# A change to a kernel

A Trainium2 kernel in Tile for eight cores. Each change is traced through the code before it is run; then its result is given, and at the end why.

## The inputs

From the reference program:

~~~python
D_MODEL = 1024
BATCH = 1
SEQ = 1024
DEPTH = 1
GRID_W = 64
CTX_LEN = 256
N_MIXERS = 2
N_MOD = 6
NORM_EPS = 1e-6
NA_HEADS = 16
NA_HEAD_DIM = D_MODEL // NA_HEADS
NA_WIN_H = 8
NA_WIN_W = 16
HY_FILTER_WIDTH = 64
HY_EMB_DIM = 33
HY_BANDS = (HY_EMB_DIM - 1) // 2
HY_SHORT_WIDTH = 3
HY_DECAY_TARGET = 1e-2
HY_SHORT_DECAY_PCT = 0.3
HY_LONG_DECAY_PCT = 1.5
D_FF = 2816
FFN_CONV_WIDTH = 3
kernel_name = 'hybrid_na_hyena_diffusion_block'
~~~

The reference program's inputs, by name, type and shape, before any split over the cores:

~~~text
x: bfloat16 [1, 1024, 1024]
c: bfloat16 [1, 1024]
ctx: bfloat16 [1, 256, 1024]
c_ctx: bfloat16 [1024]
l0_w_mod: bfloat16 [1024, 6144]
l0_b_mod: bfloat16 [6144]
l0_norm1: bfloat16 [1024]
l0_norm2: bfloat16 [1024]
l0_na_w_qkv: bfloat16 [1024, 3072]
l0_na_q_gain: bfloat16 [64]
l0_na_k_gain: bfloat16 [64]
l0_na_rpb: bfloat16 [16, 15, 31]
l0_na_w_o: bfloat16 [1024, 1024]
l0_ffn_w_up: bfloat16 [1024, 5632]
l0_ffn_conv_w: bfloat16 [3, 2816]
l0_ffn_conv_b: bfloat16 [2816]
l0_ffn_w_down: bfloat16 [2816, 1024]
l1_w_mod: bfloat16 [1024, 6144]
l1_b_mod: bfloat16 [6144]
l1_norm1: bfloat16 [1024]
l1_norm2: bfloat16 [1024]
l1_hy_w_in: bfloat16 [1024, 3072]
l1_hy_b_in: bfloat16 [3072]
l1_hy_short_w: bfloat16 [3, 3072]
l1_hy_short_b: bfloat16 [3072]
l1_hy_f_w1: bfloat16 [33, 64]
l1_hy_f_b1: bfloat16 [64]
l1_hy_f_w2: bfloat16 [64, 64]
l1_hy_f_b2: bfloat16 [64]
l1_hy_f_w3: bfloat16 [64, 64]
l1_hy_f_b3: bfloat16 [64]
l1_hy_f_wout: bfloat16 [64, 2048]
l1_hy_f_freq: bfloat16 [64]
l1_hy_d_bias: bfloat16 [1024]
l1_hy_w_out: bfloat16 [1024, 1024]
l1_hy_b_out: bfloat16 [1024]
l1_ffn_w_up: bfloat16 [1024, 5632]
l1_ffn_conv_w: bfloat16 [3, 2816]
l1_ffn_conv_b: bfloat16 [2816]
l1_ffn_w_down: bfloat16 [2816, 1024]
~~~

## The kernel

This version passes the check below.

~~~python
import numpy as np
import ml_dtypes
from concourse import act_sets, mybir
import concourse.bass as bass
from concourse.replica_groups import get_cc_xor_peer_info
F32 = mybir.dt.float32
BF = mybir.dt.bfloat16
H16 = mybir.dt.float16
ALU = mybir.AluOpType
AF = mybir.ActivationFunctionType
AX = mybir.AxisListType
ET = mybir.EngineType
G8 = [list(range(8))]
CORES = ("core_a", "core_b", "hbm")
D = 1024
KC0 = [0, 8, 24, 40]
NKC = [23, 31, 31, 24]
KR0 = [0, 4]
NKR = [11, 12]
MSK = {0: 0, 1: 1, 2: 1, 3: 2}
NEG = 1.0e30
EPS = 1e-6
def input_shard_spec():
    return {
        "c": (None, CORES),
        "c_ctx": (CORES,),
        "l0_w_mod": (CORES, None),
        "l0_na_rpb": (CORES, None, None),
        "l0_ffn_conv_w": (None, CORES),
        "l0_ffn_conv_b": (CORES,),
    }
def _masks():
    m = np.zeros((128, 6, 12 * 31), np.float32)
    for g in range(2):
        for q3, j in ((0, 0), (1, 1), (2, 3)):
            nk, nc_ = NKR[g], NKC[j]
            for p in range(128):
                qr = 8 * g + p // 16
                qc = 16 * j + p % 16
                r0 = min(max(qr - 4, 0), 8)
                c0 = min(max(qc - 8, 0), 48)
                kr = KR0[g] + np.arange(nk)
                kc = KC0[j] + np.arange(nc_)
                ok = ((kr >= r0) & (kr < r0 + 8))[:, None] & ((kc >= c0) & (kc < c0 + 16))[None, :]
                m[p, g * 3 + q3, : nk * nc_] = np.where(ok, 0.0, NEG).reshape(-1)
    return m.astype(ml_dtypes.bfloat16)
def kernel(tc, ins, outs):
    nc = tc.nc
    import contextlib
    with contextlib.ExitStack() as es:
        cp = es.enter_context(tc.tile_pool(name="const", bufs=1))
        wp = es.enter_context(tc.tile_pool(name="work", bufs=2))
        pp = es.enter_context(tc.tile_pool(name="psum", bufs=2, space=bass.MemoryType.PSUM))
        def T(shape, dt, name, tag=None):
            return cp.tile(shape, dt, name=name, tag=tag or name)
        es.enter_context(tc.manual_schedule(engines={ET.PE, ET.Activation, ET.DVE, ET.SP}))
        def mm_tile():
            return pp.tile([128, 512], F32, tag="mm", name="mm")
        def tpf_tile():
            return pp.tile([128, 512], F32, tag="tp", name="tpf")
        def tp_tile():
            return pp.tile([128, 1024], H16, tag="tp", name="tp")
        def s_tile():
            return pp.tile([128, 1024], F32, tag="S", name="S")
        DEP = mybir.DependencyInfo(mybir.DependencyClass.Sync, mybir.DependencyReason.DATA)
        def after(inst, other):
            tc.add_manual_dep(inst.ins, other.ins.name, DEP, reason="prefetch order")
        wm1 = T([128, 2048], BF, "wm1", "wm1")
        craw = T([128, 2], BF, "craw")
        nc.scalar.dma_start(out=wm1[:, 0:1024], in_=ins["l0_w_mod"][:, 0:1024])
        nc.scalar.dma_start(out=craw[:, 0:1], in_=ins["c"][0].unsqueeze(1))
        nc.scalar.dma_start(out=craw[:, 1:2], in_=ins["c_ctx"][:].unsqueeze(1))
        nc.scalar.dma_start(out=wm1[:, 1024:2048], in_=ins["l0_w_mod"][:, 1024:2048])
        NPAD = 155
        zt = T([1, 1240], BF, "zt")
        nc.vector.memset(zt[:, 0:NPAD], 0.0)
        nc.vector.memset(zt[:, NPAD + 930:1240], 0.0)
        tab = nc.dram_tensor("rpb_tab", [1, 1240], BF)
        pid = nc.sync.partition_id()
        xo = T([128, D], BF, "xo")
        for hf in range(2):
            nc.sync.dma_start(out=xo[hf * 64:(hf + 1) * 64, :], in_=ins["x"][0, bass.ds(pid * 64 + hf * 512, 64), :])
        wqkv = T([128, 8, 384], BF, "wqkv", "wqkv")
        wq_src = ins["l0_na_w_qkv"].rearrange("(k p) f -> p k f", p=128)
        def load_w(i):
            return nc.sync.dma_start(out=wqkv[:, :, i * 128:(i + 1) * 128], in_=wq_src[:, :, bass.ds(pid * 128 + i * 1024, 128)])
        load_w(1)
        idf_d = nc.inline_tensor(np.concatenate([np.eye(128), np.eye(128)[::-1]], axis=1).astype(np.float16), name="ident_h")
        idf = T([128, 256], H16, "idf")
        nc.sync.dma_start(out=idf[:], in_=idf_d[:])
        ident, flip = idf[:, 0:128], idf[:, 128:256]
        load_w(2)
        identb_d = nc.inline_tensor(np.eye(128).astype(ml_dtypes.bfloat16), name="ident_b")
        identb = T([128, 128], BF, "identb")
        nc.sync.dma_start(out=identb[:], in_=identb_d[:])
        vec = T([32, 128], BF, "vec")
        nc.sync.dma_start(out=vec[0:16, :], in_=ins["l0_b_mod"][0:2048].rearrange("(a b) -> a b", b=128))
        nc.sync.dma_start(out=vec[16:24, :], in_=ins["l0_norm1"][:].rearrange("(a b) -> a b", b=128))
        nc.sync.dma_start(out=vec[24:32, :], in_=ins["l0_norm2"][:].rearrange("(a b) -> a b", b=128))
        xc = T([32, D], BF, "xc")
        nc.sync.dma_start(out=xc[:], in_=ins["ctx"][0, bass.ds(pid * 32, 32), :])
        nc.sync.dma_start(out=zt[0:1, NPAD:NPAD + 930], in_=ins["l0_na_rpb"].rearrange("h a b -> (h a b)").unsqueeze(0))
        nc.sync.dma_start(out=tab[:, :], in_=zt[:])
        wz = T([128, 512], BF, "wz", "wdD")
        nc.vector.memset(wz[:], 0.0)
        wps = s_tile()
        def fill(n):
            for i in range(n):
                nc.tensor.matmul(wps[:, 0:512], wz[:, 0:128], wz[:], start=True, stop=True)
        fill(3)
        warm = T([128, 1], F32, "warm")
        nc.vector.memset(warm[:], 1.0)
        nc.scalar.add_instruction(mybir.InstLoadActFuncSet(name=nc.get_next_instruction_name(), act_func_set_id=[a.name for a in act_sets.SETS].index("natural_log_exp_and_others"), engine=ET.Activation, ins=[], outs=[]))
        nc.scalar.activation(warm[:], warm[:], AF.Ln)
        ones = T([128, 1], BF, "ones")
        nc.vector.memset(ones[:], 1.0)
        blk = T([128, 128], BF, "blk")
        nc.vector.memset(blk[:], 0.0)
        for h in range(2):
            nc.vector.memset(blk[64 * h:64 * h + 64, 64 * h:64 * h + 64], 1.0)
        mhalf = T([128, 1], F32, "mhalf")
        nc.vector.memset(mhalf[:], -0.5)
        epsc = T([128, 1], F32, "epsc")
        nc.vector.memset(epsc[:], EPS)
        gT32 = T([128, 14], F32, "gT32")
        nc.vector.memset(gT32[:], 0.0)
        vctx = T([128, 2, 2, 65], H16, "vctx")
        nc.vector.memset(vctx[:, :, :, 64:65], 1.0)
        V2 = T([128, 4, 4, 130], H16, "V2")
        nc.vector.memset(V2[:].rearrange("p i j (h d) -> p (i j h) d", d=65)[:, :, 64:65], 1.0)
        VW = T([128, 2, 4, 256], H16, "VW")
        for i in range(2):
            for j in range(4):
                nc.vector.memset(VW[:, i, j, 8 * NKC[j]:256], 0.0)
        Pst = [T([128, 640], H16, f"P{i}") for i in range(4)]
        for i in range(4):
            nc.vector.memset(Pst[i][:, 509:640], 0.0)
        Bt = {}
        Ball = T([128, 6660], BF, "Ball")
        bpos = 0
        for g in range(2):
            for q3, j in ((0, 0), (1, 1), (2, 3)):
                for h in range(2):
                    bw = 256 + NKR[g] * NKC[j]
                    Bt[g, q3, h] = Ball[:, bpos:bpos + bw]
                    bpos += bw
                    nc.vector.memset(Bt[g, q3, h][:, 0:256], 0.0)
        def rsqrt(out, in_, n):
            nc.scalar.activation(out, in_, AF.Ln, bias=epsc[0:out.shape[0], 0:1], scale=1.0 / n)
            nc.scalar.activation(out, out, AF.Exp, scale=-0.5)
        ss = T([128, 2], F32, "ss")
        sse = T([128, 1], F32, "sse")
        rstd = T([128, 2], F32, "rstd")
        ce = T([128, 2], F32, "ce")
        nc.scalar.activation(ce[:], craw[:], AF.Exp, scale=-1.0)
        nc.vector.tensor_scalar(ce[:], ce[:], 1.0, None, ALU.add)
        nc.vector.reciprocal(ce[:], ce[:])
        sc = T([128, 2], H16, "sc")
        nc.vector.tensor_tensor(sc[:], craw[:], ce[:], ALU.mult)
        fill(4)
        junk = wp.tile([128, D], BF, tag="w2", name="junk", bufs=4)
        nc.scalar.activation(junk[:, 0:512], xo[:, 0:512], AF.Square, accum_out=ss[:, 0:1])
        nc.vector.tensor_tensor_reduce(junk[:, 512:1024], xo[:, 512:1024], xo[:, 512:1024], 1.0 / D, EPS, ALU.mult, ALU.add, sse[:, 0:1])
        nc.scalar.activation(rstd[:, 0:1], ss[:, 0:1], AF.Ln, bias=sse[:, 0:1], scale=1.0 / D)
        nc.scalar.activation(rstd[:, 0:1], rstd[:, 0:1], AF.Exp, scale=-0.5)
        xh = wp.tile([128, D], H16, tag="w2", name="xh", bufs=4)
        mps = mm_tile()
        for ch in range(16):
            nc.tensor.matmul(mps[:, ch * 2:ch * 2 + 2], wm1[:, ch * 128:(ch + 1) * 128], sc[:], start=True, stop=True)
        m1 = T([128, 32], F32, "m1")
        m1all = T([128, 8, 32], F32, "m1all", "mall")
        hown = [T([128, 8, 64], H16, f"hown{i}") for i in range(2)] + [T([128, 8, 32], H16, "hown2")]
        hbig = T([128, 20 * 512], H16, "hbig", "big1")
        hall0 = [hbig[:, 2048 * e:2048 * e + 2048].rearrange("p (s f) -> p s f", s=8) for e in range(2)]
        hall = [hbig[:, 0:4096].rearrange("p (s f) -> p s f", s=8), hbig[:, 4096:8192].rearrange("p (s f) -> p s f", s=8),
                hbig[:, 8192:10240].rearrange("p (s f) -> p s f", s=8)]
        cm0 = tc.collective(replica_groups=G8, shared_outs=[m1all[:], hbig[:]], sems=5)
        cc0 = cm0.__enter__()
        def send_h(i):
            return cc0.remote_dma_broadcast_einops(hall[i], hown[i][:].rearrange("p k r -> p (k r)"), remote_sem=cc0.sems[i], repeat="R p f -> S p R f")
        def wait_h(i, n):
            cc0.wait_inc(cc0.sems[i], n, acquire=[hall[i]])
        m1done = nc.vector.tensor_copy(m1[:], mps[:, 0:32])
        n_m1 = cc0.remote_dma_broadcast_einops(m1all[:], m1[:], remote_sem=cc0.sems[3], repeat="R p f -> S p R f")
        tp = tp_tile()
        tpv = tp[:].rearrange("p (k r) -> p k r", k=8)
        n_h0 = []
        for e in range(2):
            nc.vector.tensor_scalar(xh[:, e * 512:e * 512 + 512], xo[:, e * 512:e * 512 + 512], rstd[:, 0:1], None, ALU.mult)
        for e in range(2):
            ks = slice(4 * e, 4 * e + 4)
            for k in range(4 * e, 4 * e + 4):
                nc.tensor.transpose(tp[:, k * 128:(k + 1) * 128], xh[:, k * 128:(k + 1) * 128], ident)
            nc.vector.tensor_copy(hown[0][:, ks, :], tpv[:, ks, 0:64])
            n_h0.append(cc0.remote_dma_broadcast_einops(hall0[e], hown[0][:, ks, :].rearrange("p k r -> p (k r)"), remote_sem=cc0.sems[(0, 4)[e]], repeat="R p f -> S p R f"))
        h1done = nc.vector.tensor_copy(hown[1][:], tpv[:, :, 64:128])
        n_h1 = send_h(1)
        cc0.wait_inc(cc0.sems[3], n_m1, acquire=[m1all[:]])
        m1s = T([128, 16, 2], F32, "m1s")
        nc.vector.tensor_reduce(m1s[:].rearrange("p k c -> p (k c)"), m1all[:].rearrange("p r f -> p f r"), AX.X, ALU.add)
        vps2 = pp.tile([128, 64], BF, tag="mm", name="vps2")
        nc.tensor.transpose(vps2[:, 0:32], vec[:], identb[0:32, 0:32])
        vecT = T([128, 32], F32, "vecT")
        nc.vector.tensor_copy(vecT[:], vps2[:, 0:32])
        xoT = T([128, 8, 128], BF, "xoT")
        xo_ps = pp.tile([128, 1024], BF, tag="tp", name="xops")
        for k in range(8):
            nc.tensor.transpose(xo_ps[:, k * 128:(k + 1) * 128], xo[:, k * 128:(k + 1) * 128], identb[:])
        N1, N2 = vecT[:, 16:24], vecT[:, 24:32]
        b1p = T([128, 8], F32, "b1p")
        nc.vector.tensor_scalar(b1p[:], vecT[:, 8:16], 1.0, None, ALU.add)
        after(load_w(0), h1done)
        TL = 480
        Tall = T([128, 2, TL], BF, "Tall")
        for h in range(2):
            nc.sync.dma_start(
                out=Tall[:, h, :],
                in_=bass.AP(tensor=tab, offset=NPAD + h * 465 - 132, ap=[[31, 8], [1, 16], [1, TL]]),
            )
        mk_d = nc.inline_tensor(_masks(), name="na_masks")
        mk = T([128, 6, 372], BF, "mk")
        nc.sync.dma_start(out=mk[:, 0:3, :], in_=mk_d[:, 0:3, :])
        gk = T([2, 128], BF, "gk")
        for i, nm in enumerate(("l0_na_q_gain", "l0_na_k_gain")):
            nc.sync.dma_start(out=gk[i:i + 1, :].rearrange("o (h d) -> o h d", h=2),
                              in_=ins[nm][:].unsqueeze(0).unsqueeze(0).broadcast_to([1, 2, 64]))
        cvr = T([4, 352], BF, "cvr")
        nc.sync.dma_start(out=cvr[0:3, :], in_=ins["l0_ffn_conv_w"][:, :])
        nc.sync.dma_start(out=cvr[3:4, :], in_=ins["l0_ffn_conv_b"][:].unsqueeze(0))
        identf_d = nc.inline_tensor(np.eye(64).astype(np.float32), name="ident_f")
        identf = T([64, 64], F32, "identf")
        nc.sync.dma_start(out=identf[:], in_=identf_d[:])
        A1 = T([128, 8, 2], F32, "A1")
        SH1 = T([128, 8, 2], H16, "SH1")
        nc.vector.tensor_tensor(A1[:], m1s[:, 8:16, :], b1p[:].unsqueeze(2).broadcast_to([128, 8, 2]), ALU.add)
        nc.vector.tensor_tensor(A1[:], A1[:], N1.unsqueeze(2).broadcast_to([128, 8, 2]), ALU.mult)
        nc.vector.tensor_tensor(SH1[:], m1s[:, 0:8, :], vecT[:, 0:8].unsqueeze(2).broadcast_to([128, 8, 2]), ALU.add)
        wx = T([128, 8, 384], H16, "wx")
        def scale_w(c, nact):
            cs = slice(c * 128, c * 128 + 128)
            for k in range(8):
                if k >= 8 - nact:
                    nc.scalar.activation(wx[:, k, cs], wqkv[:, k, cs], AF.Identity, scale=A1[:, k, 0:1])
                else:
                    nc.vector.tensor_scalar(wx[:, k, cs], wqkv[:, k, cs], A1[:, k, 0:1], None, ALU.mult)
        bcol = T([128, 4], F32, "bcol")
        def bias_cols(chunks):
            ps = mm_tile()
            for c in chunks:
                for k in range(8):
                    nc.tensor.matmul(ps[:, c:c + 1], wqkv[:, k, c * 128:(c + 1) * 128], SH1[:, k, 0:1], start=(k == 0), stop=(k == 7))
            nc.vector.tensor_copy(bcol[:, chunks[0]:chunks[-1] + 1], ps[:, chunks[0]:chunks[-1] + 1])
        Tn = T([128, 2, TL], BF, "Tn")
        fill(1)
        scale_w(1, 3)
        bias_cols([1])
        for e in range(2):
            cc0.wait_inc(cc0.sems[(0, 4)[e]], n_h0[e], acquire=[hall0[e]])
        qT = T([128, 2, 4, 8, 16], H16, "qT")
        kT = T([128, 1280], H16, "kT")
        qkd = {}
        ps_of, sum_of = {}, {}
        def proj(nm, i, mid=None):
            c = "qkv".index(nm)
            n = 512 if i < 2 else 256
            if nm == "v":
                ps = mm_tile()[:, 0:n]
            elif (nm, i) == ("q", 1):
                ps = mm_tile()[:, 0:n]
                sum_of[nm, i] = pp.tile([128, 512], F32, tag="tp", name="qs")[:, 0:n]
            else:
                S = s_tile()
                ps = S[:, 0:n]
                sum_of[nm, i] = S[:, 512:512 + n]
            ps_of[nm, i] = ps
            hv = hall[i].rearrange("p s (k r) -> p s k r", k=8)
            w = wx if i < 2 else wqkv
            for k in range(8):
                rhs = hall0[k // 4].rearrange("p s (k r) -> p s k r", k=4)[:, :, k % 4, :] if i == 0 else hv[:, :, k, :]
                nc.tensor.matmul(ps, w[:, k, c * 128:(c + 1) * 128], rhs, start=(k == 0), stop=(k == 7))
                if k == 4 and mid:
                    mid()
        def qk_sq(nm, i):
            c = "qkv".index(nm)
            ps = ps_of[nm, i]
            n = ps.shape[1]
            sq = wp.tile([128, 512], BF, tag="sq", name="sq", bufs=2)
            qkd["sq", nm, i] = sq
            if i < 2:
                return nc.scalar.activation(sq[:, 0:n], ps, AF.Square, bias=bcol[:, c:c + 1])
            return nc.scalar.activation(sq[:, 0:n], ps, AF.Square)
        def qk_sum(nm, i):
            n = 512 if i < 2 else 256
            nc.tensor.matmul(sum_of[nm, i], blk[:], qkd["sq", nm, i][:, 0:n], start=True, stop=True)
        def qk_rs(nm, i):
            n = 512 if i < 2 else 256
            rs = qkd["rs", nm, i] = wp.tile([128, 512], F32, tag="w2", name="rs", bufs=4)
            rsqrt(rs[:, 0:n], sum_of[nm, i], 64)
        def qk_fin(nm, i):
            qk_rs(nm, i)
            qk_ap(nm, i)
        def qk_ap(nm, i):
            c = "qkv".index(nm)
            ps = ps_of[nm, i]
            n = ps.shape[1]
            rs = qkd["rs", nm, i]
            if nm == "q":
                qn = wp.tile([128, 512], H16, tag="vt", name="qn", bufs=2)
                nc.vector.scalar_tensor_tensor(qn[:], ps, bcol[:, c:c + 1], rs[:], ALU.add, ALU.mult)
                qkd["q", i] = nc.vector.tensor_scalar(qT[:, i].rearrange("p j u v -> p u j v"), qn[:].rearrange("p (u j v) -> p u j v", u=8, j=4),
                                                      qkg[:, 0:1], None, ALU.mult)
            elif i < 2:
                qkd["k", i] = nc.vector.scalar_tensor_tensor(kT[:, i * 512:i * 512 + 512], ps, bcol[:, c:c + 1], rs[:], ALU.add, ALU.mult)
            else:
                qkd["k", i] = nc.vector.tensor_tensor(kT[:, 1024:1280], ps, rs[:, 0:256], ALU.mult)
        def v_ev(i):
            vt = qkd["v", i] = wp.tile([128, 512], H16, tag="vt", name="vt", bufs=2)
            if i < 2:
                nc.scalar.activation(vt[:], ps_of["v", i], AF.Identity, bias=bcol[:, 2:3])
                v3 = vt[:].rearrange("p (r c) -> p r c", c=64)
                for j in range(4):
                    nc.vector.tensor_copy(VW[:, i, j, 0:8 * NKC[j]].rearrange("p (r c) -> p r c", r=8), v3[:, :, KC0[j]:KC0[j] + NKC[j]])
            else:
                nc.scalar.copy(vt[:, 0:256], ps_of["v", i])
        def v_tp(i):
            tp = tp_tile()
            if i < 2:
                for ii in range(2):
                    for j in range(4):
                        b = (ii * 4 + j) * 128
                        nc.tensor.transpose(tp[:, b:b + 128], VW[:, i, j, 4 * ii * NKC[j]:4 * ii * NKC[j] + 128], ident)
                for ii in range(2):
                    nc.vector.tensor_copy(V2[:, 2 * i + ii].rearrange("p j (h d) -> p j h d", h=2)[:, :, :, 0:64],
                                          tp[:, ii * 512:ii * 512 + 512].rearrange("p (j h d) -> p j h d", j=4, h=2))
            else:
                for ci in range(2):
                    nc.tensor.transpose(tp[:, ci * 128:ci * 128 + 128], qkd["v", i][:, ci * 128:ci * 128 + 128], ident)
                nc.vector.tensor_copy(vctx[:, :, :, 0:64], tp[:, 0:256].rearrange("p (c h d) -> p c h d", c=2, h=2))
        def build_bias(g, part=((0, 0), (1, 1), (2, 3))):
            for q3, j in part:
                for h in range(2):
                    n = NKR[g] * NKC[j]
                    off = 132 + (KR0[g] - 8 * g) * 31 + (KC0[j] - 16 * j)
                    src = Tn[:, h, off:off + NKR[g] * 31].rearrange("p (a b) -> p a b", b=31)[:, :, 0:NKC[j]]
                    nc.vector.tensor_tensor(Bt[g, q3, h][:, 256:256 + n].rearrange("p (a b) -> p a b", b=NKC[j]),
                                            mk[:, g * 3 + q3, 0:n].rearrange("p (a b) -> p a b", b=NKC[j]), src, ALU.subtract)
        proj("k", 0)
        k0mm = qk_sq("k", 0)
        for i in (1,):
            after(nc.sync.dma_start(out=mk[:, 3 * i:3 * i + 3, :], in_=mk_d[:, 3 * i:3 * i + 3, :]), k0mm)
        scale_w(2, 3)
        bias_cols([2])
        proj("v", 0)
        nc.scalar.activation(junk[0:32, :], xc[:], AF.Square, accum_out=ss[0:32, 1:2])
        rsqrt(rstd[0:32, 1:2], ss[0:32, 1:2], D)
        xch = wp.tile([32, D], H16, tag="w2", name="xch", bufs=4)
        nc.vector.tensor_scalar(xch[:], xc[:], rstd[0:32, 1:2], None, ALU.mult)
        tpc = tp_tile()
        for k in range(8):
            nc.tensor.transpose(tpc[:, k * 32:(k + 1) * 32], xch[:, k * 128:(k + 1) * 128], ident[0:32, 0:32])
        hc = wp.tile([128, 8, 32], F32, tag="hc", name="hc", bufs=1)
        nc.vector.tensor_tensor(hc[:], tpc[:, 0:256].rearrange("p (k r) -> p k r", k=8), A1[:, :, 1:2].broadcast_to([128, 8, 32]), ALU.mult)
        hcdone = nc.vector.tensor_tensor(hown[2][:], hc[:], SH1[:, :, 1:2].broadcast_to([128, 8, 32]), ALU.add)
        n_h2 = send_h(2)
        wait_h(1, n_h1)
        wait_h(2, n_h2)
        cm0.__exit__(None, None, None)
        nc.vector.tensor_copy(xoT[:], xo_ps[:].rearrange("p (k r) -> p k r", k=8))
        qk_sum("k", 0)
        qk_rs("k", 0)
        scale_w(0, 3)
        qk_ap("k", 0)
        proj("k", 1)
        bias_cols([0])
        v_ev(0)
        for h in range(2):
            tS = pp.tile([128, 512], F32, tag="tp", name="tS")
            nc.tensor.matmul(tS[:, 0:TL], flip, Tall[:, h, :], start=True, stop=True)
            nc.scalar.copy(Tn[:, h, :], tS[:, 0:TL])
        build_bias(0)
        qk_sq("k", 1)
        def sum_k1():
            qk_sum("k", 1)
            qk_rs("k", 1)
        proj("q", 0, sum_k1)
        qk_sq("q", 0)
        gp = pp.tile([128, 64], BF, tag="mm", name="gp")
        nc.tensor.transpose(gp[:, 0:2], gk[:], identb[0:2, 0:2])
        for i in range(3):
            n = 128 if i < 2 else 96
            nc.tensor.transpose(gp[0:n, 2 + 4 * i:6 + 4 * i], cvr[:, i * 128:i * 128 + n], identb[0:4, 0:4])
        nc.vector.tensor_copy(gT32[:, 0:10], gp[:, 0:10])
        nc.vector.tensor_copy(gT32[0:96, 10:14], gp[0:96, 10:14])
        qkg = T([128, 1], F32, "qkg")
        nc.vector.tensor_tensor(qkg[:], gT32[:, 0:1], gT32[:, 1:2], ALU.mult)
        nc.vector.tensor_scalar(qkg[:], qkg[:], -0.125, None, ALU.mult)
        CW = gT32[:, 2:14].rearrange("p (t w) -> p t w", w=4)
        CB = CW[:, :, 3]
        qk_ap("k", 1)
        build_bias(1)
        v_tp(0)
        def sum_q0():
            qk_sum("q", 0)
            qk_rs("q", 0)
        proj("v", 1, sum_q0)
        proj("k", 2)
        v_ev(1)
        qk_ap("q", 0)
        qk_sq("k", 2)
        v_tp(1)
        qk_sum("k", 2)
        proj("q", 1)
        qk_fin("k", 2)
        qk_sq("q", 1)
        wm2 = T([128, 4096], BF, "wm2", "wm2")
        b2 = T([32, 128], BF, "b2")
        for i in range(2):
            after(nc.sync.dma_start(out=wm2[:, 2048 * i:2048 * i + 2048], in_=ins["l0_w_mod"][:, 2048 + 2048 * i:4096 + 2048 * i]), qkd["k", 0])
        nc.sync.dma_start(out=b2[:], in_=ins["l0_b_mod"][2048:6144].rearrange("(a b) -> a b", b=128))
        A2 = T([128, 8], F32, "A2")
        m2all = T([128, 8, 32], F32, "m2all", "mall")
        m2 = T([128, 32], F32, "m2")
        m2s = T([128, 32], F32, "m2s")
        b2T = T([128, 32], F32, "b2T")
        md = {}
        def mod2():
            mps = mm_tile()
            for ch in range(32):
                nc.tensor.matmul(mps[:, ch:ch + 1], wm2[:, ch * 128:(ch + 1) * 128], sc[:, 0:1], start=True, stop=True)
            md["m2"] = nc.vector.tensor_copy(m2[:], mps[:, 0:32])
            cc_wait(cc_send(m2all[:], m2[:], repeat="R p f -> S p R f"))
        def mod2_b():
            nc.vector.tensor_reduce(m2r[:], m2all[:].rearrange("p r f -> p f r"), AX.X, ALU.add)
            nc.gpsimd.tensor_tensor(m2s[:], m2r[:], b2T[:], ALU.add)
            nc.gpsimd.tensor_tensor(A2[:], m2s[:, 16:24], N2, ALU.mult)
            nc.gpsimd.tensor_copy(SH2h[:], SH2)
            nc.gpsimd.tensor_tensor(A2[:], A2[:], N2, ALU.add)
        m2r = T([128, 32], F32, "m2r")
        SH2h = T([128, 8], H16, "SH2h")
        def mod2_t():
            tpb = pp.tile([128, 1024], BF, tag="tp", name="tpb")
            nc.tensor.transpose(tpb[:, 0:32], b2[:], identb[0:32, 0:32])
            nc.vector.tensor_copy(b2T[:], tpb[:, 0:32])
        G1, SH2, G2 = m2s[:, 0:8], m2s[:, 8:16], m2s[:, 24:32]
        wo = T([128, 8, D], BF, "wo", "wo")
        wup = T([128, 8, 2, 352], BF, "wup")
        wdA = T([128, 3, 3, D], BF, "wdA", "big1")
        wdB = T([128, 3, 3, D], BF, "wdB")
        wdC = T([128, 3, D], BF, "wdC", "wqkv")
        wdD = T([128, 3, D], BF, "wdD", "wdD")
        wdn = [wdB[:, 0], wdB[:, 1], wdB[:, 2], wdD[:], wdA[:, 0], wdA[:, 1], wdA[:, 2], wdC[:]]
        def load_wo(i, dep):
            after(nc.sync.dma_start(out=wo[:, 4 * i:4 * i + 4, :], in_=ins["l0_na_w_o"].rearrange("(k p) f -> p k f", p=128)[:, 4 * i:4 * i + 4, :]), dep)
        def load_wup(dep):
            wu_src = ins["l0_ffn_w_up"].rearrange("(k p) f -> p k f", p=128)
            for i in range(2):
                for kk in range(0, 8, 4):
                    after(nc.sync.dma_start(out=wup[:, kk:kk + 4, i, :], in_=wu_src[:, kk:kk + 4, bass.ds(pid * 352 + i * 2816, 352)]), dep)
        def load_wdn(s, dep):
            after(nc.sync.dma_start(out=wdn[s][:, 0:2, :], in_=ins["l0_ffn_w_down"][s * 352:s * 352 + 256, :].rearrange("(t p) f -> p t f", p=128)), dep)
            after(nc.sync.dma_start(out=wdn[s][0:96, 2, :], in_=ins["l0_ffn_w_down"][s * 352 + 256:s * 352 + 352, :]), dep)
        kT3 = kT[:, 0:1024].rearrange("p (r c) -> p r c", c=64)
        CG = [(0, 0, 32), (0, 32, 32), (1, 0, 64)]
        oTs = [T([128, 8, n], H16, f"oTs{c}") for c, (g, o, n) in enumerate(CG)]
        oTr = [T([128, 8, n], H16, f"oTr{c}") for c, (g, o, n) in enumerate(CG)]
        units = [(g, j, h) for g in range(2) for j in range(4) for h in range(2)]
        st = {}
        def geo(u):
            g, j, h = units[u]
            nr, ncl = NKR[g], NKC[j]
            n = 256 + nr * ncl
            nb0 = min(nr, 256 // ncl)
            off = 256 - nb0 * ncl
            chunks = [(0, 128), (128, 128)]
            for i in range(3):
                chunks.append((256 + 4 * i * ncl, min(4, nr - 4 * i) * ncl))
            return g, j, h, nr, ncl, n, nb0, off, chunks
        def at_s(p, mid=None, pre=None):
            Ss = [s_tile(), s_tile()]
            for piece in range(3):
                for hh in range(2):
                    g, j, h, nr, ncl, n, nb0, off, chunks = geo(2 * p + hh)
                    S = Ss[hh]
                    hp = slice(64 * h, 64 * h + 64)
                    lhs = qT[hp, g, j, :, :].rearrange("p u v -> p (u v)")
                    if piece == 0:
                        nc.tensor.matmul(S[:, off:off + 256], lhs, kT[hp, 1024:1280], start=True, stop=True)
                    elif piece == 1:
                        nc.tensor.matmul(S[:, off + 256:512], lhs, kT3[hp, KR0[g]:KR0[g] + nb0, KC0[j]:KC0[j] + ncl], start=True, stop=True)
                    elif nr > nb0:
                        nc.tensor.matmul(S[:, 512:512 + (nr - nb0) * ncl], lhs, kT3[hp, KR0[g] + nb0:KR0[g] + nr, KC0[j]:KC0[j] + ncl], start=True, stop=True)
            if pre:
                pre()
            for hh in range(2):
                u = 2 * p + hh
                g, j, h, nr, ncl, n, nb0, off, chunks = geo(u)
                sb = wp.tile([128, 640], F32, tag="sb", name="sb", bufs=2)
                mx = wp.tile([128, 1], F32, tag="mx", name="mx", bufs=4)
                nc.vector.tensor_tensor_reduce(sb[:, 0:n], Ss[hh][:, off:off + n], Bt[g, MSK[j], h], 1.0, 3.0e38, ALU.add, ALU.min, mx[:])
                P = Pst[u % 4]
                st["exp", u] = nc.scalar.activation(P[:, 0:n], sb[:, 0:n], AF.Exp, bias=mx[:, 0:1], scale=-1.0)
                st[u] = P
                if hh == 0 and mid:
                    mid()
        def at_t(u):
            g, j, h, nr, ncl, n, nb0, off, chunks = geo(u)
            P = st[u]
            tp = tp_tile()
            for ci, (c0, w) in enumerate(chunks):
                nc.tensor.transpose(tp[:, ci * 128:(ci + 1) * 128], P[:, c0:c0 + 128], ident)
            nc.tensor.transpose(tp[:, 640:768], P[:, 0:128], ident)
            PT = wp.tile([128, 640], H16, tag="PT", name="PT", bufs=4)
            if u % 2 == 1:
                nc.scalar.copy(PT[:], tp[:, 0:640])
            else:
                nc.vector.tensor_copy(PT[:], tp[:, 0:640])
            st[u] = PT
        def at_v(u):
            g, j, h, nr, ncl, n, nb0, off, chunks = geo(u)
            PT = st[u]
            if h == 0:
                st["o", g, j] = tpf_tile() if u >= 14 else mm_tile()
            ops = st["o", g, j]
            o = ops[:, h * 65:(h + 1) * 65]
            for ci, (c0, w) in enumerate(chunks):
                rhs = vctx[:, ci, h, :] if ci < 2 else V2[0:w, KR0[g] // 4 + ci - 2, j, h * 65:(h + 1) * 65]
                nc.tensor.matmul(o, PT[0:w, ci * 128:(ci + 1) * 128], rhs, start=(ci == 0), stop=(ci == 4))
            if h == 1:
                o3 = ops[:, 0:130].rearrange("p (h d) -> p h d", h=2)
                rc = wp.tile([128, 2, 1], F32, tag="rc", name="rc")
                nc.vector.reciprocal(rc[:], o3[:, :, 64:65])
                on = wp.tile([128, 2, 64], H16, tag="on", name="on")
                nc.vector.tensor_tensor(on[:], o3[:, :, 0:64], rc[:].broadcast_to([128, 2, 64]), ALU.mult)
                st["on", g, j] = on
        def at_n(u):
            g, j, h = units[u]
            tp = pp.tile([128, 128], H16, tag="tp" if u >= 13 else "mm", name="tpn")
            nc.tensor.transpose(tp[:, 0:128], st["on", g, j][:].rearrange("p h d -> p (h d)"), ident)
            st["n", u // 2] = nc.scalar.copy(oTs[2 if g else j // 2][:, :, (16 * j if g else 16 * (j % 2)):][:, :, 0:16], tp[:, 0:128].rearrange("p (r c) -> p r c", c=16))
        ob = {}
        x1T = [T([128, 8, 64], F32, f"x1T{g}") for g in range(2)]
        h2 = [T([128, 8, n], H16, f"h2_{c}") for c, (g, o, n) in enumerate(CG)]
        h2t = T([128, 8192], H16, "h2t", "xin")
        h2v = [h2t[:, 2048 * c:2048 * c + 2048].rearrange("p (s k r) -> p s k r", s=8, k=8) for c in range(2)]
        h2e = h2t[:, 4096:8192].rearrange("p (e s k r) -> p e s k r", e=2, s=8, k=4)
        def h2rhs(c, k):
            return h2v[c][:, :, k, :] if c < 2 else h2e[:, k // 4, :, k % 4, :]
        def open_mid():
            ob["cm"] = tc.collective(replica_groups=G8, shared_outs=[m2all[:], oTr[0][:], oTr[1][:], oTr[2][:], h2t[:], gTr[0][:]], sems=9)
            ob["cc"] = ob["cm"].__enter__()
            ob["i"] = 0
        def cc_send(dst, src, **kw):
            sem = ob["cc"].sems[ob["i"]]
            ob["i"] += 1
            n = ob["cc"].remote_dma_broadcast_einops(dst, src, remote_sem=sem, **kw)
            return sem, n, dst
        def cc_wait(t):
            ob["cc"].wait_inc(t[0], t[1], acquire=[t[2]])
        def exchange_o(c):
            cc_wait(cc_send(oTr[c][:], oTs[c][:], rearrange="R P S F -> S P R F"))
        def oproj_a(c, half):
            g, o, n = CG[c]
            if half == 0:
                st["sq", c] = wp.tile([128, 8, n], BF, tag="w2", name="sq2", bufs=4)
                st["xA", c] = wp.tile([128, 8, n], F32, tag="w2", name="x1A", bufs=4)
            ps3 = mm_tile()[:, 0:4 * n].rearrange("p (j r) -> p j r", j=4)
            hs = slice(4 * half, 4 * half + 4)
            x1 = x1T[g][:, hs, o:o + n]
            for j in range(4):
                for s in range(8):
                    jj = 4 * half + j
                    nc.tensor.matmul(ps3[:, j, :], wo[:, s, jj * 128:(jj + 1) * 128], oTr[c][:, s, :], start=(s == 0), stop=(s == 7))
            gx = wp.tile([128, 4, n], F32, tag="gx", name="gx", bufs=1)
            nc.vector.tensor_tensor(gx[:], ps3, G1[:, hs].unsqueeze(2).broadcast_to([128, 4, n]), ALU.mult)
            eng = nc.gpsimd if c == 0 else nc.vector
            eng.tensor_tensor(x1, gx[:], xoT[:, hs, g * 64 + o:g * 64 + o + n], ALU.add)
            if c:
                oproj_q(c, half)
            nc.gpsimd.tensor_tensor(st["xA", c][:, hs, :], x1, A2[:, hs].unsqueeze(2).broadcast_to([128, 4, n]), ALU.mult)
        def oproj_q(c, half):
            g, o, n = CG[c]
            hs = slice(4 * half, 4 * half + 4)
            nc.scalar.activation(st["sq", c][:, hs, :], x1T[g][:, hs, o:o + n], AF.Square)
        def oproj_b(c):
            g, o, n = CG[c]
            pn = st["pn", c] = mm_tile()
            for j in range(8):
                nc.tensor.matmul(pn[0:n, 0:1], st["sq", c][:, j, :], ones[:], start=(j == 0), stop=(j == 7))
            r2 = st["r2", c] = wp.tile([64, 1], F32, tag="r2", name="r2")
            rsqrt(r2[0:n, :], pn[0:n, 0:1], D)
        def oproj_c(c):
            g, o, n = CG[c]
            nc.tensor.matmul(st["pn", c][:, 64:64 + n], st["r2", c][0:n, 0:1].broadcast_to([n, 128]), identf[0:n, 0:n], start=True, stop=True)
        def oproj_d(c):
            g, o, n = CG[c]
            pn = st["pn", c]
            xr = wp.tile([128, 8, n], H16, tag="w2", name="xr", bufs=4)
            w = 4 if c == 2 else 8
            sent = []
            for hf in range(8 // w):
                ks = slice(w * hf, w * hf + w)
                nc.vector.tensor_tensor(xr[:, ks, :], st["xA", c][:, ks, :], pn[:, 64:64 + n].unsqueeze(1).broadcast_to([128, w, n]), ALU.mult)
                st["h2", c] = nc.vector.tensor_tensor(h2[c][:, ks, :], xr[:, ks, :], SH2h[:, ks].unsqueeze(2).broadcast_to([128, w, n]), ALU.add)
                lo = 2048 * (c + hf)
                sent.append(cc_send(h2t[:, lo:lo + 2048].rearrange("p (s f) -> p s f", s=8), h2[c][:, ks, :].rearrange("p k r -> p (k r)"), repeat="R p f -> S p R f"))
            for t in sent:
                cc_wait(t)
        gT = [T([128, 3, 512], BF, f"gT{g}", ("mk", "gT1")[g]) for g in range(2)]
        gTr = [T([128, 8, 3, 64], BF, f"gTr{g}", f"wm{g + 1}") for g in range(2)]
        edge = T([128, 3, 4], F32, "edge")
        def clear_g():
            nc.vector.memset(edge[:], 0.0)
            for g in range(2):
                nc.vector.memset(gT[g][:, 2, :], 0.0)
        def up(g, t):
            for i in (1, 0):
                up_mm(2, t, i)
            return up_ev(g, t)
        def up_mm(c, t, i):
            n = 128 if t < 2 else 96
            if i == 1 and c != 1:
                if (c, t) == (0, 2):
                    st["up", t] = (mm_tile(), mm_tile())
                else:
                    S = s_tile()
                    st["up", t] = (S[:, 0:512], S[:, 512:1024])
            o = st["up", t][1 - i][0:n, :]
            if c < 2:
                o = o.rearrange("p (s r) -> p s r", r=64)[:, :, 32 * c:32 * c + 32]
            for k in range(8):
                nc.tensor.matmul(o, wup[:, k, i, t * 128:t * 128 + n], h2rhs(c, k), start=(k == 0), stop=(k == 7))
        def up_ev(g, t):
            n = 128 if t < 2 else 96
            pg, pa = (x[0:n, :] for x in st["up", t])
            tt = wp.tile([128, 512], F32, tag="w2", name="tt", bufs=4)
            tv = tt[0:n, :]
            first = nc.scalar.activation(tv, pg, AF.Identity, bias=CB[0:n, t:t + 1], scale=CW[0:n, t, 1:2])
            nc.vector.scalar_tensor_tensor(tv[:, 1:512], pg[:, 0:511], CW[0:n, t, 0:1], tv[:, 1:512], ALU.mult, ALU.add)
            nc.vector.scalar_tensor_tensor(tv[:, 0:511], pg[:, 1:512], CW[0:n, t, 2:3], tv[:, 0:511], ALU.mult, ALU.add)
            if g == 0:
                nc.vector.tensor_copy(edge[0:n, t, 0:1], tv[:, 511:512])
                nc.vector.tensor_copy(edge[0:n, t, 1:2], pa[:, 511:512])
                nc.vector.tensor_copy(edge[0:n, t, 2:3], pg[:, 511:512])
            else:
                nc.vector.scalar_tensor_tensor(tv[:, 0:1], edge[0:n, t, 2:3], CW[0:n, t, 0:1], tv[:, 0:1], ALU.mult, ALU.add)
            ge = wp.tile([128, 512], F32, tag="w2", name="ge", bufs=4)
            nc.scalar.activation(ge[0:n, :], tv, AF.Gelu)
            m = 511 if g == 0 else 512
            nc.vector.tensor_tensor(gT[g][0:n, t, 0:m], pa[:, 0:m], ge[0:n, 0:m], ALU.mult)
            return first
        def up_edge():
            pe = tpf_tile()
            for t in range(3):
                n = 128 if t < 2 else 96
                for k in range(8):
                    nc.tensor.matmul(pe[0:n, t:t + 1], wup[:, k, 1, t * 128:t * 128 + n], h2e[:, k // 4, 0, k % 4, 0:1], start=(k == 0), stop=(k == 7))
            nc.vector.tensor_copy(edge[:, 0:2, 3], pe[:, 0:2])
            nc.vector.tensor_copy(edge[0:96, 2, 3:4], pe[0:96, 2:3])
            e = wp.tile([128, 3], F32, tag="e", name="e")
            nc.vector.tensor_tensor(e[:], edge[:, :, 3], CW[:, :, 2], ALU.mult)
            nc.vector.tensor_tensor(e[:], e[:], edge[:, :, 0], ALU.add)
            e2 = wp.tile([128, 3], F32, tag="e2", name="e2")
            nc.scalar.activation(e2[:], e[:], AF.Gelu)
            nc.vector.tensor_tensor(gT[0][:, :, 511], e2[:], edge[:, :, 1], ALU.mult)
        def exchange_g(g):
            return cc_send(gTr[g][:], gT[g][:].rearrange("p t (s f) -> p t s f", s=8), rearrange="R P t S F -> S P R t F")
        fin = [T([64, D], BF, f"fin{g}", ("xo", "Tall")[g]) for g in range(2)]
        finr = [T([64, 8, D], BF, f"finr{g}", ("wo", "Ball")[g]) for g in range(2)]
        def down(g, parts):
            for j0, nj in parts:
                ps = mm_tile()
                ps3 = ps[:, 0:nj * 64].rearrange("p (j r) -> p j r", j=nj)
                for j in range(nj):
                    jj = j0 + j
                    for s in range(8):
                        for t in range(3):
                            n = 128 if t < 2 else 96
                            nc.tensor.matmul(ps3[:, j, :], wdn[s][0:n, t, jj * 128:(jj + 1) * 128], gTr[g][0:n, s, t, :],
                                             start=(s == 0 and t == 0), stop=(s == 7 and t == 2))
                    if j == min(1, nj - 2):
                        finish(KEEP[g, j0])
                ob = wp.tile([128, nj, 64], BF, tag="w2", name="ob", bufs=4)
                for j in range(nj):
                    jj = j0 + j
                    nc.vector.scalar_tensor_tensor(ob[:, j, :], ps3[:, j, :], G2[:, jj:jj + 1], x1T[g][:, jj, :], ALU.mult, ALU.add)
                pend.append((g, j0, nj, ob))
        KEEP = {(0, 0): 0, (0, 4): 0, (1, 0): 0, (1, 2): 0, (1, 4): 0, (1, 6): 0}
        pend = []
        finpos = [0, 0]
        waits = []
        fcc = {}
        def open_fin(n):
            fcc["cm"] = tc.collective(replica_groups=G8, shared_outs=[gTr[1][:], finr[0][:], finr[1][:]], sems=n)
            fcc["cc"] = fcc["cm"].__enter__()
            fcc["i"] = 0
            ob.update(cc=fcc["cc"], i=n - 1)
        def close_fin():
            while waits:
                drain()
            fcc["cm"].__exit__(None, None, None)
        def drain():
            g, c0, w, fr, rs, n = waits.pop(0)
            nc.sync.dma_start(out=outs[0][0, g * 512:(g + 1) * 512, c0:c0 + w].rearrange("(s p) d -> p s d", p=64), in_=fr)
        def finish(keep=0):
            if not pend:
                return
            g, j0, nj, ob = pend.pop()
            w = nj * 128
            tp = pp.tile([64, 1024], BF, tag="tp", name="tpo")
            for j in range(nj):
                nc.tensor.transpose(tp[:, j * 128:(j + 1) * 128], ob[:, j, :], identb[:])
            c0 = j0 * 128
            fs = fin[g][:, c0:c0 + w]
            nc.vector.tensor_copy(fs, tp[:, 0:w])
            ff = finr[g][:].rearrange("p s d -> p (s d)")[:, finpos[g]:finpos[g] + 8 * w]
            finpos[g] += 8 * w
            fr = ff.rearrange("p (s d) -> p s d", s=8)
            cc = fcc["cc"]
            rs = cc.sems[fcc["i"]]
            fcc["i"] += 1
            n = 0
            for arm in tc.SwitchCoreId([ET.Pool], n=128):
                r = arm.logical % 8
                to = get_cc_xor_peer_info(arm.logical, r)
                cc.remote_dma(fr[:, r, :], fs, remote_sem=rs, pid=to.peer_pid, routing_id=to.peer_routing_id, dma_engine_mask=to.peer_dma_mask)
                if r == 0:
                    n = sum(bin(get_cc_xor_peer_info(arm.logical + q, q).peer_dma_mask).count("1") for q in range(8))
                    cc.wait_inc(rs, n, acquire=[fr])
            waits.append((g, c0, w, fr, rs, n))
            while len(waits) > keep:
                drain()
        NP = len(units) // 2
        def attn_step(i):
            at_s(i, (lambda: at_n(2 * i - 5)) if i >= 3 else None, (lambda: oproj_b(0)) if i == 7 else None)
            if i == 4:
                exchange_o(0)
            if i == 6:
                exchange_o(1)
            if i >= 1:
                at_t(2 * i - 2)
                if i == 7:
                    oproj_c(0)
                    oproj_d(0)
                at_t(2 * i - 1)
            if i == 6:
                oproj_a(0, 1)
            if i >= 2:
                at_v(2 * i - 4)
                at_v(2 * i - 3)
            if i == 5:
                oproj_a(0, 0)
                oproj_q(0, 0)
            if i == 6:
                oproj_q(0, 1)
        open_mid()
        clear_g()
        for i in range(NP):
            attn_step(i)
            if i == 0:
                proj("v", 2)
                qk_sum("q", 1)
                v_ev(2)
                qk_rs("q", 1)
                load_wup(qkd["k", 1])
            if i == 1:
                v_tp(2)
                qk_ap("q", 1)
                mod2()
                load_wo(0, st["exp", 0])
            if i == 2:
                mod2_t()
                load_wo(1, st["exp", 4])
            if i == 3:
                mod2_b()
            if i == 5:
                load_wdn(0, st["exp", 10])
        at_t(14)
        oproj_a(1, 0)
        oproj_a(1, 1)
        at_t(15)
        at_n(11)
        at_v(12)
        at_v(13)
        oproj_b(1)
        at_v(14)
        at_v(15)
        up_mm(0, 0, 1)
        at_n(13)
        at_n(15)
        exchange_o(2)
        oproj_c(1)
        oproj_d(1)
        load_wdn(1, st["h2", 1])
        load_wdn(2, st["h2", 1])
        up_mm(0, 0, 0)
        up_mm(0, 1, 1)
        oproj_a(2, 0)
        oproj_a(2, 1)
        up_mm(0, 1, 0)
        oproj_b(2)
        up_mm(1, 0, 1)
        nc.scalar.activation(warm[:], warm[:], AF.Gelu)
        oproj_c(2)
        oproj_d(2)
        up_mm(1, 0, 0)
        for i in range(3, 8):
            load_wdn(i, st["h2", 2])
        up_ev(0, 0)
        for i in (1, 0):
            up_mm(1, 1, i)
        up_ev(0, 1)
        for g in range(2):
            after(nc.gpsimd.memset(finr[g][:].rearrange("p s d -> p (s d)").bitcast(F32), 0.0), st["h2", 2])
        for c in (0, 1):
            for i in (1, 0):
                up_mm(c, 2, i)
        up_ev(0, 2)
        up_edge()
        g0 = exchange_g(0)
        cc_wait(g0)
        ob["cm"].__exit__(None, None, None)
        open_fin(7)
        up(1, 0)
        up(1, 1)
        up(1, 2)
        g1 = exchange_g(1)
        cc_wait(g1)
        down(0, [(0, 4), (4, 4)])
        down(1, [(0, 2), (2, 2), (4, 2), (6, 2)])
        finish()
        close_fin()
~~~

## The check

Each version is built for the chip and then run in the instruction-level simulator with its race detector on. The run must end, and the outputs must be finite and agree with the reference within bounds. A version can fail by a data race, a semaphore race, a deadlock, NaN or inf, wrong values, a read of memory that it has not written, or a refusal by the build. The simulator fills memory that was never written with NaN and refuses most reads of bytes that still belong to an earlier tile. Tile gives a tile its slot at its first write; tiles of one tag take their slots in the order in which the code first writes them, while other ready work may be reordered; a deadlock over slots is found when the kernel is built.

## Change 1, to the kernel above

~~~diff
--- before.py
+++ after.py
@@ -89,7 +89,6 @@
         idf = T([128, 256], H16, "idf")
         nc.sync.dma_start(out=idf[:], in_=idf_d[:])
         ident, flip = idf[:, 0:128], idf[:, 128:256]
-        load_w(2)
         identb_d = nc.inline_tensor(np.eye(128).astype(ml_dtypes.bfloat16), name="ident_b")
         identb = T([128, 128], BF, "identb")
         nc.sync.dma_start(out=identb[:], in_=identb_d[:])
@@ -97,6 +96,7 @@
         nc.sync.dma_start(out=vec[0:16, :], in_=ins["l0_b_mod"][0:2048].rearrange("(a b) -> a b", b=128))
         nc.sync.dma_start(out=vec[16:24, :], in_=ins["l0_norm1"][:].rearrange("(a b) -> a b", b=128))
         nc.sync.dma_start(out=vec[24:32, :], in_=ins["l0_norm2"][:].rearrange("(a b) -> a b", b=128))
+        load_w(2)
         xc = T([32, D], BF, "xc")
         nc.sync.dma_start(out=xc[:], in_=ins["ctx"][0, bass.ds(pid * 32, 32), :])
         nc.sync.dma_start(out=zt[0:1, NPAD:NPAD + 930], in_=ins["l0_na_rpb"].rearrange("h a b -> (h a b)").unsqueeze(0))
@@ -180,6 +180,7 @@
             return cc0.remote_dma_broadcast_einops(hall[i], hown[i][:].rearrange("p k r -> p (k r)"), remote_sem=cc0.sems[i], repeat="R p f -> S p R f")
         def wait_h(i, n):
             cc0.wait_inc(cc0.sems[i], n, acquire=[hall[i]])
+        fill(4)
         m1done = nc.vector.tensor_copy(m1[:], mps[:, 0:32])
         n_m1 = cc0.remote_dma_broadcast_einops(m1all[:], m1[:], remote_sem=cc0.sems[3], repeat="R p f -> S p R f")
         tp = tp_tile()
@@ -191,24 +192,46 @@
             ks = slice(4 * e, 4 * e + 4)
             for k in range(4 * e, 4 * e + 4):
                 nc.tensor.transpose(tp[:, k * 128:(k + 1) * 128], xh[:, k * 128:(k + 1) * 128], ident)
+            if e == 0:
+                fill(1)
             nc.vector.tensor_copy(hown[0][:, ks, :], tpv[:, ks, 0:64])
             n_h0.append(cc0.remote_dma_broadcast_einops(hall0[e], hown[0][:, ks, :].rearrange("p k r -> p (k r)"), remote_sem=cc0.sems[(0, 4)[e]], repeat="R p f -> S p R f"))
-        h1done = nc.vector.tensor_copy(hown[1][:], tpv[:, :, 64:128])
-        n_h1 = send_h(1)
-        cc0.wait_inc(cc0.sems[3], n_m1, acquire=[m1all[:]])
-        m1s = T([128, 16, 2], F32, "m1s")
-        nc.vector.tensor_reduce(m1s[:].rearrange("p k c -> p (k c)"), m1all[:].rearrange("p r f -> p f r"), AX.X, ALU.add)
         vps2 = pp.tile([128, 64], BF, tag="mm", name="vps2")
         nc.tensor.transpose(vps2[:, 0:32], vec[:], identb[0:32, 0:32])
         vecT = T([128, 32], F32, "vecT")
         nc.vector.tensor_copy(vecT[:], vps2[:, 0:32])
+        N1, N2 = vecT[:, 16:24], vecT[:, 24:32]
+        b1p = T([128, 8], F32, "b1p")
+        nc.vector.tensor_scalar(b1p[:], vecT[:, 8:16], 1.0, None, ALU.add)
+        cc0.wait_inc(cc0.sems[3], n_m1, acquire=[m1all[:]])
+        m1s = T([128, 16, 2], F32, "m1s")
+        nc.vector.tensor_reduce(m1s[:].rearrange("p k c -> p (k c)"), m1all[:].rearrange("p r f -> p f r"), AX.X, ALU.add)
         xoT = T([128, 8, 128], BF, "xoT")
         xo_ps = pp.tile([128, 1024], BF, tag="tp", name="xops")
         for k in range(8):
             nc.tensor.transpose(xo_ps[:, k * 128:(k + 1) * 128], xo[:, k * 128:(k + 1) * 128], identb[:])
-        N1, N2 = vecT[:, 16:24], vecT[:, 24:32]
-        b1p = T([128, 8], F32, "b1p")
-        nc.vector.tensor_scalar(b1p[:], vecT[:, 8:16], 1.0, None, ALU.add)
+        A1 = T([128, 8, 2], F32, "A1")
+        SH1 = T([128, 8, 2], H16, "SH1")
+        nc.vector.tensor_tensor(A1[:], m1s[:, 8:16, :], b1p[:].unsqueeze(2).broadcast_to([128, 8, 2]), ALU.add)
+        nc.vector.tensor_tensor(A1[:], A1[:], N1.unsqueeze(2).broadcast_to([128, 8, 2]), ALU.mult)
+        nc.vector.tensor_tensor(SH1[:], m1s[:, 0:8, :], vecT[:, 0:8].unsqueeze(2).broadcast_to([128, 8, 2]), ALU.add)
+        h1done = nc.vector.tensor_copy(hown[1][:], tpv[:, :, 64:128])
+        n_h1 = send_h(1)
+        wx = T([128, 8, 384], H16, "wx")
+        def scale_w(c, nact):
+            cs = slice(c * 128, c * 128 + 128)
+            for k in range(8):
+                if k >= 8 - nact:
+                    nc.scalar.activation(wx[:, k, cs], wqkv[:, k, cs], AF.Identity, scale=A1[:, k, 0:1])
+                else:
+                    nc.vector.tensor_scalar(wx[:, k, cs], wqkv[:, k, cs], A1[:, k, 0:1], None, ALU.mult)
+        bcol = T([128, 4], F32, "bcol")
+        def bias_cols(chunks):
+            ps = mm_tile()
+            for c in chunks:
+                for k in range(8):
+                    nc.tensor.matmul(ps[:, c:c + 1], wqkv[:, k, c * 128:(c + 1) * 128], SH1[:, k, 0:1], start=(k == 0), stop=(k == 7))
+            nc.vector.tensor_copy(bcol[:, chunks[0]:chunks[-1] + 1], ps[:, chunks[0]:chunks[-1] + 1])
         after(load_w(0), h1done)
         TL = 480
         Tall = T([128, 2, TL], BF, "Tall")
@@ -230,26 +253,6 @@
         identf_d = nc.inline_tensor(np.eye(64).astype(np.float32), name="ident_f")
         identf = T([64, 64], F32, "identf")
         nc.sync.dma_start(out=identf[:], in_=identf_d[:])
-        A1 = T([128, 8, 2], F32, "A1")
-        SH1 = T([128, 8, 2], H16, "SH1")
-        nc.vector.tensor_tensor(A1[:], m1s[:, 8:16, :], b1p[:].unsqueeze(2).broadcast_to([128, 8, 2]), ALU.add)
-        nc.vector.tensor_tensor(A1[:], A1[:], N1.unsqueeze(2).broadcast_to([128, 8, 2]), ALU.mult)
-        nc.vector.tensor_tensor(SH1[:], m1s[:, 0:8, :], vecT[:, 0:8].unsqueeze(2).broadcast_to([128, 8, 2]), ALU.add)
-        wx = T([128, 8, 384], H16, "wx")
-        def scale_w(c, nact):
-            cs = slice(c * 128, c * 128 + 128)
-            for k in range(8):
-                if k >= 8 - nact:
-                    nc.scalar.activation(wx[:, k, cs], wqkv[:, k, cs], AF.Identity, scale=A1[:, k, 0:1])
-                else:
-                    nc.vector.tensor_scalar(wx[:, k, cs], wqkv[:, k, cs], A1[:, k, 0:1], None, ALU.mult)
-        bcol = T([128, 4], F32, "bcol")
-        def bias_cols(chunks):
-            ps = mm_tile()
-            for c in chunks:
-                for k in range(8):
-                    nc.tensor.matmul(ps[:, c:c + 1], wqkv[:, k, c * 128:(c + 1) * 128], SH1[:, k, 0:1], start=(k == 0), stop=(k == 7))
-            nc.vector.tensor_copy(bcol[:, chunks[0]:chunks[-1] + 1], ps[:, chunks[0]:chunks[-1] + 1])
         Tn = T([128, 2, TL], BF, "Tn")
         fill(1)
         scale_w(1, 3)
@@ -344,15 +347,19 @@
                     src = Tn[:, h, off:off + NKR[g] * 31].rearrange("p (a b) -> p a b", b=31)[:, :, 0:NKC[j]]
                     nc.vector.tensor_tensor(Bt[g, q3, h][:, 256:256 + n].rearrange("p (a b) -> p a b", b=NKC[j]),
                                             mk[:, g * 3 + q3, 0:n].rearrange("p (a b) -> p a b", b=NKC[j]), src, ALU.subtract)
+        scale_w(2, 3)
         proj("k", 0)
         k0mm = qk_sq("k", 0)
         for i in (1,):
             after(nc.sync.dma_start(out=mk[:, 3 * i:3 * i + 3, :], in_=mk_d[:, 3 * i:3 * i + 3, :]), k0mm)
-        scale_w(2, 3)
         bias_cols([2])
         proj("v", 0)
         nc.scalar.activation(junk[0:32, :], xc[:], AF.Square, accum_out=ss[0:32, 1:2])
         rsqrt(rstd[0:32, 1:2], ss[0:32, 1:2], D)
+        qk_sum("k", 0)
+        qk_rs("k", 0)
+        qk_ap("k", 0)
+        proj("k", 1)
         xch = wp.tile([32, D], H16, tag="w2", name="xch", bufs=4)
         nc.vector.tensor_scalar(xch[:], xc[:], rstd[0:32, 1:2], None, ALU.mult)
         tpc = tp_tile()
@@ -366,11 +373,7 @@
         wait_h(2, n_h2)
         cm0.__exit__(None, None, None)
         nc.vector.tensor_copy(xoT[:], xo_ps[:].rearrange("p (k r) -> p k r", k=8))
-        qk_sum("k", 0)
-        qk_rs("k", 0)
         scale_w(0, 3)
-        qk_ap("k", 0)
-        proj("k", 1)
         bias_cols([0])
         v_ev(0)
         for h in range(2):
~~~

### Trace

1. The diff, hunk by hunk.
   - `load_w(2)` moves behind the `vec` loads on SP (`wqkv[:, :, 256:384]`).
   - `fill(4)` is added before `m1done`, and `fill(1)` after the e == 0 transposes (`wps`, tag S).
   - `vps2`, `vecT` and `b1p` move before the m1 wait. `A1` and `SH1` move up. `h1done` and `send_h(1)` move behind them. The `wx` and `bcol` helpers move with them.
   - `scale_w(2, 3)` moves before `proj("k", 0)`.
   - `qk_sum`, `qk_rs` and `qk_ap` of k 0, with `proj("k", 1)`, move before `xch`. They now precede `send_h(2)`, `wait_h(1, n_h1)`, `wait_h(2, n_h2)` and the exit of `cm0`.
   - `scale_w(0, 3)` stays behind the exit.

2. `load_w(2)`: its first readers are `scale_w(2, 3)` and `bias_cols([2])`, far below. `vec` is complete before its transpose, and `identb` is loaded before it. SP has nothing here that waits on a later instruction. This closes.

3. Do the fills disturb a live bank? `fill` writes `wps[:, 0:512]` with `start=True`. `wps` is the first S tile, two banks wide. The transposes write `tp` (tag tp), and `mps` has tag mm. The memory sums to 2·1 (mm) + 2·1 (tp) + 2·2 (S) = 8 banks, so these are disjoint. The next S tile, for k 0, takes the other slot. The one for k 1 takes the slot of `wps` after the last fill, which is still the `fill(1)` ahead of `scale_w(1, 3)`. This closes.

4. Names and order on DVE. `b1p` reads `vecT[:, 8:16]`, written two lines above. `A1` reads `m1s`, written after `cc0.wait_inc(cc0.sems[3], n_m1, acquire=[m1all[:]])`. Can the later `h1done` close a cycle between cores? The m1 wait needs only the peers' m1 broadcasts, each sent after `m1done`, which precedes any m1 wait. `h1done` reads `tp`, which stays live until then. `xo_ps` takes the second tp slot and `tpc` takes the first after `h1done`. No cycle appears.

5. Tags mm and w2. The mm order is `mps`, `vps2`, bias 1, bias 2, v 0, bias 0. Bias 0 takes the slot of bias 2, already copied to `bcol`. The w2 order is `junk`, `xh`, `rs` of k 0, `xch`: four tiles for four slots. The later `rs` of k 1 takes the slot of `xh`, whose last readers, the transposes, are issued earlier. This closes.

6. `scale_w(2, 3)` before `proj("k", 0)` writes `wx[:, k, 256:384]`; the projection reads columns 128:256. The mk DMA still follows `k0mm`. No conflict.

7. Who writes what the moved `proj("k", 1)` reads? With i = 1, c = 1 and n = 512, it takes `hv = hall[1]` with eight heads of `hv[:, :, k, :]`. `hall[1]` is `hbig[:, 4096:8192]`. At k = 0 the right operand is 8 × 64 columns at offset 0 of each 512-wide slab; at k = 4 the offset is 256, at k = 7 it is 448. All eight slabs s are read, one from each core.

8. The bytes arrive by `send_h(1)`, a remote broadcast that raises `cc0.sems[1]`. The receiving side is ordered by `cc0.wait_inc(cc0.sems[1], n, acquire=[hall[1]])`, and the only call is `wait_h(1, n_h1)`, now printed after `proj("k", 1)`. PE is in `manual_schedule`, so its code order stands. A dependency from that acquire cannot reach earlier readers; for these eight matmuls the wait is a later access.

9. Does an earlier wait cover it? The e loop waits `sems[0]` and `sems[4]` and acquires only `hall0[0]` and `hall0[1]`, columns 0:4096. The m1 wait acquires `m1all`. The local `hown[1]` copy orders the send on this core only, and peers run unsynchronised. The Trainium skill's DMA page states that two DMAs are not ordered even on one engine, and that the completion semaphore is the ordering available. Landing of `hall0` therefore says nothing of `hall[1]`.

10. Do k 0 and v 0 in front supply enough time? They, with the sums and `qk_ap("k", 0)`, probably let the bytes land, which would make the values right, but time is not an order. If they had not landed, the matmuls would meet unwritten bytes.

11. The rest: `qk_sum("k", 0)` reads `sq` of k 0 and `blk`, and `qk_ap` reads `bcol[:, 1:2]`, all written earlier. `scale_w(0, 3)` still precedes `proj("q", 0)`. These close.

12. Weighing: one fault, certain on every schedule. PE's read of `hbig[:, 4096:8192]` is unordered with the remote writes of eight cores, because its wait now comes after it. The forecast is a data race reported by the detector; a read of unwritten bytes is the less likely first report.

Verdict before the run: it fails with a data race (chance of passing: 4 in 100).

### Result

The version failed with a data race.

~~~text
concourse.bass_interp.WorkerRaceCondition: Worker process crashed during simulation: 2 (exit code 1), 3 (exit code 1), 4 (exit code 1), 5 (exit code 1), 6 (exit code 1), 7 (exit code 1), 8 (exit code 1)
Worker 2 raised bass_rust.RaceCondition: Multi-core race on hbig_231: prior op issued by core 1, current op issued by core 1 (detected on core 1)
READ(hbig_231) without proper synchronization with prior op WRITE(hbig_231) that updates collective_1_88 to 2, but this READ only waited on collective_1_88 >= 0.
Prior Instruction I-282 :  PL RemoteDMABroadcastHostgenTriggerAnt wait:S[DVE_88]>=53 out=[dt.float16@hbig_231_set+4096:[[10240, 128], [1, 4096]]] in=[dt.float16@hown1_229_set:[[512, 128], [1, 512]]] contiguous_bytes=1024 remote_sem=102 remote_sem_name=collective_1_88 local_sem_update=SyncUpdate(sync_type='semaphore', id=110, ant_name='DMAHOSTGEN0_88', update_mode='sem-add-imm', update_value=16, update_reg=None) src_stride_d=0 src_stride_i=262144 src_stride_j=0 dst_stride_s=1024 dst_stride_i=262144 dst_stride_j=0 dim_i=128 dim_j=1 dst_shared=False cce=0 cce_dtype=0 replica_group_size=8 port_pee [cut]
Current Instruction I-371 :  PE Matmult wait:S[DMAHOSTGEN0_88]>=32 out=[dt.float32@S_370_set:[[1024, 128], [1, 512]]] in=[dt.float16@hbig_231_set+4096:[[10240, 128], [512, 8], [1, 64]], dt.float16@wx_283_set+128:[[3072, 128], [1, 128]]] start_tensor_calc=True stop_tensor_calc=False tile_size=(128, 128) tile_position=(0, 0) ldweights=False  layer=timed_kernel
Prior Instruction Traceback:
File "kernel.py", line 219, in kernel
n_h1 = send_h(1)
File "kernel.py", line 180, in send_h
return cc0.remote_dma_broadcast_einops(hall[i], hown[i][:].rearrange("p k r -> p (k r)"), remote_sem=cc0.sems[i], repeat="R p f -> S p R f")
~~~

## Trying a fix

Steps 7 to 9 found this fault: I-371 is the first matmul of `proj("k", 1)`, reading `hbig` at +4096, and I-282 is `send_h(1)`. The read waited on `collective_1_88 >= 0`. The repair must declare `wait_h(1, n_h1)` before that projection, which may stay early.

~~~diff
--- before.py
+++ after.py
@@ -360,4 +360,5 @@
         qk_rs("k", 0)
         qk_ap("k", 0)
+        wait_h(1, n_h1)
         proj("k", 1)
         xch = wp.tile([32, D], H16, tag="w2", name="xch", bufs=4)
@@ -370,5 +371,4 @@
         hcdone = nc.vector.tensor_tensor(hown[2][:], hc[:], SH1[:, :, 1:2].broadcast_to([128, 8, 32]), ALU.add)
         n_h2 = send_h(2)
-        wait_h(1, n_h1)
         wait_h(2, n_h2)
         cm0.__exit__(None, None, None)
~~~

The declaration now precedes the eight matmuls, so each waits for the full count on `hall[1]`. PE then holds the `tpc` transposes and `send_h(2)` until every peer's h1 has landed. Each peer's `send_h(1)` needs only `h1done` and the m1 exchange, so no cycle between cores is seen. Slots and semaphore counts stay as they were. What remains is a second fault hidden by the early stop, which seems unlikely. Chance of passing: 90 in 100.

The patched version passed the check.

The run confirms that the misplaced declaration was the fault and that no second one lay behind it; the patched version was not run on a chip. The patch cures the fault: the declaration holds the reads of `hall[1]`, which need it. Because PE keeps its code order, the `tpc` transposes, and with them `send_h(2)`, also wait until h1 has landed. Putting `proj("k", 1)` back below the old wait would also mend it, but takes back that move.

## Why change 1 failed

`wait_inc` as used here holds no engine itself: this core's accesses of its `acquire=` buffers that come later in the code wait for the count. The push brings 2 from each of eight senders, 16 in all, and only the full count shows that `hall[1]` has landed. Before change 1, `proj("k", 1)` stood after `wait_h(1, n_h1)`, which protected its reads.

On a chip this can do harm: nothing holds PE until the peers' bytes land, and the Trainium skill's DMA page makes the full completion count the available ordering, so the matmul may read stale data. Whether it would on a given run is not run.

The trace in hindsight. The forecast was right. Steps 7 to 9 decided it. Step 7 is false in "eight heads of `hv[:, :, k, :]`": `k` runs over eight 128-channel chunks of the 1024 model channels, not heads; its offsets 0, 256 and 448 hold. Step 4's "written two lines above" is a miscount without effect: the copy into `vecT` stands three lines above the `tensor_scalar` that reads `vecT[:, 8:16]`. Step 10's "probably let the bytes land" was a guess about timing that no run shows. The result settles which report comes first, a race and not a read of unwritten bytes. The trace named no second fault, and the patched version passed with the other moves of change 1 kept.

To carry over. When a consumer of a remotely written buffer is moved earlier, check that the `wait_inc` whose `acquire=` names that buffer still stands before it in the code; a wait on another part of the same tile, such as `hall0`, does not cover it.
